# A change to a kernel

A Trainium2 kernel in raw Bass. Each change is traced through the code before it is run; then its result is given, and at the end why.

## The inputs

From the reference program:

~~~python
D_MODEL = 1024
BATCH = 1
SEQ = 256
DEPTH = 1
D_MIX = D_MODEL
SC_WIDTH = D_MIX // 4
SC_GROUPS = 4
SC_KERNEL = 3
GDN_WIDTH = D_MIX // 2
GDN_HEADS = 4
GDN_HEAD_DIM = GDN_WIDTH // GDN_HEADS
GDN_CONV = 4
GDN_CHUNK = 64
SB_WIDTH = D_MIX - SC_WIDTH - GDN_WIDTH
SB_HEADS = 4
SB_HEAD_DIM = SB_WIDTH // SB_HEADS
SB_BLOCK = 128
D_FF = 256 * ((8 * D_MODEL // 3 + 255) // 256)
FFN_CONV = 3
NORM_EPS = 1e-6
SPLIT_SIZES = (SC_WIDTH, SC_WIDTH, SC_WIDTH,
               GDN_WIDTH, GDN_WIDTH, GDN_WIDTH, GDN_WIDTH, GDN_HEADS, GDN_HEADS,
               SB_WIDTH, SB_WIDTH, SB_WIDTH)
D_IN_PROJ = 3 * SC_WIDTH + 4 * GDN_WIDTH + 2 * GDN_HEADS + 3 * SB_WIDTH
HEAD_DIM = 64
N_DIFF_HEADS = D_MODEL // 256
DIFF_WIDTH = N_DIFF_HEADS * 2 * HEAD_DIM
N_NAT_HEADS = D_MODEL // 128
NAT_WIDTH = N_NAT_HEADS * HEAD_DIM
MIX_WIDTH = DIFF_WIDTH + NAT_WIDTH
GRID_W = 64
NAT_KH_MAX = 8
NAT_KW = 16
Q_BLOCK = 128
N_EXPERTS = 32
TOP_K = 4
D_FF_EXPERT = D_MODEL
MOE_BLOCK = 128
def setup_inputs(seed=0):
    out = dict(first_inputs(seed))
    for name, value in second_inputs(seed + 1).items():
        if name != "x":
            out[name + "_2"] = value
    return out
def setup_inputs(seed=0):
    import zlib
    import numpy as np
    out = dict(_drawn_inputs(seed))
    spreads = {}
    factors = {'g_post_mix_2': 2.681,
     'lam_k2_2': 8.0,
     'g_subln_2': 2.942,
     'nat_rpb_2': 5.052,
     'g_post_ffn_2': 8.0,
     'b1_2': 8.0,
     'b2_2': 8.0}
    for name, (base, spread) in spreads.items():
        noise = np.random.default_rng([zlib.crc32(name.encode()), seed]).standard_normal(out[name].shape)
        drawn = base * np.exp(spread * noise) if base else spread * noise
        out[name] = __import__('jax').numpy.asarray(drawn.astype(out[name].dtype))
    for name, factor in factors.items():
        out[name] = (out[name] * factor).astype(out[name].dtype)
    return out
~~~

## The kernel

This version passes the check below. Parts that the changes do not touch are left out, as marked.

~~~python
from contextlib import ExitStack
import numpy as np
import concourse.bass as bass
from concourse import mybir
F32 = mybir.dt.float32
I32 = mybir.dt.int32
ALU = mybir.AluOpType
ACT = mybir.ActivationFunctionType
AX_X = mybir.AxisListType.X
P = 128
D = 1024
L = 256
KC = D // P
T = L // P
DFF = 2816
NH = 4
M8 = T * NH
GCH = 64
NCH = L // GCH
NE = 32
TOPK = 4
CAP = 32
EPS = 1e-6
BIG = 1.0e30
NPIECE = 4096
PIN, PADA, PMO, PUP, PDN, PIN2, POUT = 7, 12, 2, 11, 6, 6, 2
FIRST = dict(inp=0)
FIRST["mo"] = FIRST["inp"] + PIN
FIRST["ada"] = FIRST["mo"] + PMO
FIRST["up"] = FIRST["ada"] + PADA
FIRST["dn"] = FIRST["up"] + PUP
FIRST["in2"] = FIRST["dn"] + PDN
FIRST["out"] = FIRST["in2"] + PIN2
NSTREAM = FIRST["out"] + POUT
NSLOT1, NSLOT = 4, 8
NPMAX = 64
# ... lines 37 to 42 left out
NCONST = _at
# ... lines 44 to 49 left out
NVEC = _at
def first_block_and_moe(nc, consts, vecs, stream, bada, rows, natb, w1, w2, b1, b2, x, out):
    ctx = ExitStack()
    with ctx:
        TOTAL = 53100
        mem = ctx.enter_context(nc.sbuf_tensor("mem", [P, TOTAL], F32))
        flat = ctx.enter_context(nc.psum_tensor("acc", [P, 8 * 512], F32))
        sems = {}
        def S(name):
            if name not in sems:
                sems[name] = ctx.enter_context(nc.semaphore(name))
            return sems[name]
        NORMS = [1, 2, "f", 3, "m", 4, "e"]
        SQUARES = dict(zip(NORMS, np.cumsum([T, T, T, T, 2 * T, T, 2 * T]).tolist()))
        STEPS = dict(
            pe_step=("ab_done gcol_done gb_done bb_done kk_done at_done krow vrow u w osum modc lams dsum lg pos cum pmt pp"),
            act_step=("eg dt wt_in osq orstd elam dsq do y_nat drstd ee"),
            dve_step=("sc_prod a8 egl_d gdt atm y_sc orinv y_gdn screp lamp nlam drinv y_diff mask lgs cnr cum_in"))
        STEPS = {engine: names.split() for engine, names in STEPS.items()}
        signalled = {engine: [] for engine in STEPS}
        def engine_of(name):
            return [engine for engine, names in STEPS.items() if name in names][0]
        def step(name):
            engine = engine_of(name)
            return S(engine), STEPS[engine].index(name) + 1
        def signal(name):
            engine = engine_of(name)
            signalled[engine].append(name)
            assert signalled[engine] == STEPS[engine][:len(signalled[engine])], name
            return S(engine), 1
        def at(off, n):
            return mem[:, off:off + n]
        def bank(b, n=1):
            return flat[:, 512 * b:512 * (b + n)]
        def three(ap, a):
            return ap.rearrange("p (a b) -> p a b", a=a)
        ring = three(at(0, NSLOT * NPIECE), NSLOT)
        WORK = NSLOT1 * NPIECE
        base = NSLOT * NPIECE
        X = three(at(base, 2048), T)
        XN = three(at(base + 2048, 2048), T)
        HT = three(at(base + 4096, 2048), KC)
        YT = three(at(base + 6144, 2048), KC)
        CST, VEC = base + 8192, base + 8192 + NCONST
        BC = VEC + NVEC
        EX = BC + 3072
        assert TOTAL - EX >= 5632 + 150
        WFIN, G1B, G2B = (at(BC + 1024 * i, 1024) for i in range(3))
        def const(name):
            o, w = CO[name]
            return at(CST + o, w)
        def vec(name):
            o, w = VO[name]
            return at(VEC + o, w)
        ident, ones, before, after = const("ident"), const("ones"), const("before"), const("after")
        upto, same = const("upto"), const("same")
        level = three(const("level"), 6)
        def W(i, n=1024):
            return at(WORK + 1024 * i, n)
        def E(i, n=1024, o=0):
            return at(EX + 1024 * i + o, n)
        SM = EX + 5632
        tiny = [SM]
        def small(n):
            r = at(tiny[0], n)
            tiny[0] += n
            assert tiny[0] <= TOTAL
            return r
# ... lines 118 to 121 left out
        MODC = small(32)
        GW1, GW2 = small(8), small(8)
        lam2, nlam = small(4), small(1)
        nmx, sme, rcs = small(4), small(4), small(4)
        silc = small(8)
        KT, QT, VT, GZ, ABC, BBC, EG, DT, MLT, ATM, XI, XIT, KB, KD, VB, WT = (W(i) for i in range(16))
        YL, CL, OT, U, VN = ABC, BBC, DT, XI, E(0)
        SBQ, SBK, SBV, SCP, SCB, SCY = (E(1 + i // 2, 512, 512 * (i % 2)) for i in range(6))
        SQR = E(4)
        OS = E(4)
        ST = E(5, 512)
        SB1 = at(base + 4096, 768)
        SB2 = at(base + 4096 + 768, 768)
        MODR = at(base + 2048, 1536)
        SCREP = at(base + 4096 + 1536, 256)
        GT = W(0, 22 * L)
        UC = W(6)
        UC2 = W(7)
        DQ, DK, NQ, NK, DV, NV = (W(i) for i in range(6))
        NB = W(6, 4096)
        SC = [W(10, 512), at(WORK + 10240 + 512, 512)]
        PA = [W(11, 512), at(WORK + 11 * 1024 + 512, 512)]
        PT = [W(12, 512), at(WORK + 12 * 1024 + 512, 512)]
        DO = W(13)
        DSQ = W(14)
        DRS = W(15)
        B1 = at(BC, 2048)
        B2 = at(base + 6144, 1024)
        tmp = [base + 6144 + 1024, base + 6144 + 2048]
        def temp(n):
            tmp[0] += n
            assert tmp[0] <= tmp[1]
            return at(tmp[0] - n, n)
        LG, MASK, EE, GATE, PM = (three(temp(64), T) for _ in range(5))
        LX, MR = three(temp(80), T), three(temp(80), T)
        V8, IR = three(temp(16), T), three(temp(16), T)
        GSUM, CNR, CCE, CCI, CT1 = temp(2), temp(1), temp(1), temp(1), temp(1)
        OH, RM = temp(NPMAX), temp(NPMAX)
        PP, GP = three(temp(T * NPMAX), T), three(temp(T * NPMAX), T)
        tmp = [EX, EX + 5632]
        GLU, LIN, SIG, HID, AT = (temp(256) for _ in range(5))
        YS, GS, XG = temp(256), temp(256), three(temp(256), 2)
        SEL, SG, SGT = three(temp(T * CAP), T), three(temp(256), T), temp(256)
        OHB = temp(CAP)
        PMT, GTT = temp(256), temp(256)
        passes = ctx.enter_context(nc.sbuf_tensor("passes", [1, 72], I32))
        H2R = XN
        slot_base = [len([n for n in range(NSTREAM) if n % NSLOT1 == s]) if s < NSLOT1 else 0 for s in range(NSLOT)]
        ESTEP = 4
        EPIECES = 6 * ESTEP
        assert EPIECES % NSLOT == 0
        block = ctx.enter_context(nc.Block())
        def taken(n, slots=NSLOT1):
            return n // slots + 1
        UPEEL = 3
        assert (FIRST["up"] + UPEEL) % NSLOT1 == 0 and (PUP - UPEEL) % NSLOT1 == 0
        def piece(eng, n):
            eng.wait_ge(S(f"slot{n % NSLOT1}_loaded"), 16 * taken(n))
            return ring[:, n % NSLOT1, :]
        def used(n):
            for part, one, ends in (("out", "out_k", "out_done"), ("in2", "proj2", None), ("dn", "down_k", "down_done"),
                                    ("up", "up", None), ("ada", "ada", None), ("mo", "mo_k", "mo_done"), ("inp", "proj", None)):
                if n >= FIRST[part]:
                    j = n - FIRST[part]
                    if part in ("inp", "in2"):
                        return S(one), 2 * j + 2
                    if part == "ada":
                        return S(one), j // 4 + 1
                    if part == "up":
                        return S(one), j + 1
                    last = {"mo": PMO, "dn": PDN, "out": POUT}[part] - 1
                    return (S(ends), 4) if j == last else (S(one), j + 1)
        @block.sync
        def _(sp):
            sp.dma_start(at(base, 2048), x).then_inc(S("x_in"), 16)
            sp.dma_start(at(CST, NCONST), consts).then_inc(S("const_in"), 16)
            sp.dma_start(at(VEC, NVEC), vecs).then_inc(S("vec_in"), 16)
            def load(n):
                if n >= NSLOT1:
                    sp.wait_ge(*used(n - NSLOT1))
                sp.dma_start(ring[:, n % NSLOT1, :], stream[n]).then_inc(S(f"slot{n % NSLOT1}_loaded"), 16)
            for n in range(FIRST["mo"]):
                load(n)
            sp.dma_start(at(BC, 3072), rows).then_inc(S("rows_in"), 16)
            sp.wait_ge(S("xT"), 4)
            sp.dma_start(MODR, bada).then_inc(S("bada_in"), 16)
            for n in range(FIRST["mo"], FIRST["up"] + UPEEL):
                load(n)
            sp.wait_ge(S("ada"), 3)
            with sp.Fori(0, (PUP - UPEEL) // NSLOT1) as i:
                for j in range(NSLOT1):
                    n0 = FIRST["up"] + UPEEL + j
                    sp.wait_ge(S("up"), NSLOT1 * i + j + UPEEL + 1 - NSLOT1)
                    sp.dma_start(ring[:, n0 % NSLOT1, :],
                                 stream[bass.ds(NSLOT1 * i + n0, 1)].rearrange("a p n -> (a p) n"))\
                      .then_inc(S(f"slot{n0 % NSLOT1}_loaded"), 16)
            for n in range(FIRST["dn"], FIRST["in2"] + 4):
                load(n)
            sp.wait_ge(S("down_done"), 4)
            sp.dma_start(NB, natb).then_inc(S("natb_in"), 16)
            for n in range(FIRST["in2"] + 4, NSTREAM):
                load(n)
            def expert_piece(i, n):
                e, r = divmod(n, 6)
                src = w1[bass.ds(4 * ESTEP * i + 4 * e + r, 1)] if r < 4 else w2[bass.ds(2 * ESTEP * i + 2 * e + r - 4, 1)]
                sp.dma_start(ring[:, n % NSLOT, :], src.rearrange("a p n -> (a p) n"))\
                  .then_inc(S(f"slot{n % NSLOT}_loaded"), 16)
            for n in range(NSLOT):
                if n < NSLOT1:
                    sp.wait_ge(*used(NSTREAM - NSLOT1 + (n - NSTREAM) % NSLOT1))
                elif n == NSLOT1:
                    sp.wait_ge(*step("y_diff"))
                    sp.wait_ge(*step("y_nat"))
                expert_piece(0, n)
            sp.wait_ge(S("x4"), T)
            sp.dma_start(B1[0:NE, :], b1).then_inc(S("b_in"), 16)
            sp.dma_start(B2[0:NE, :], b2).then_inc(S("b_in"), 16)
            with sp.Fori(0, NE // ESTEP - 1) as i:
                for j in range(EPIECES):
# ... lines 241 to 249 left out
        def pe_norm(i):
            pe = nc.tensor
            pe.wait_ge(S("xn"), T * i)
            if i == 1:
                pe.wait_ge(S("const_in"), 16)
            for k in range(KC):
                for t in range(T):
                    o = 512 * (k // 2) + 256 * (k % 2) + 128 * t
                    last = nc.tensor.transpose(flat[:, o:o + 128], XN[:, t, 128 * k:128 * k + 128], ident)
                if k % 2:
                    last.then_inc(S("xT"), 1)
        def hT_ready(pe, i):
            pe.wait_ge(S("hT_dve"), 2 * i)
            pe.wait_ge(S("hT_act"), 2 * i)
        def pe_rows(n0, nk, lhs, done, first_bank=0):
            for k in range(nk):
                wp = piece(nc.tensor, n0 + k // 4)
                for t in range(T):
                    for h in range(2):
                        last = nc.tensor.matmul(bank(first_bank + 2 * t + h), lhs[:, k, 128 * t:128 * t + 128],
                                                wp[:, 1024 * (k % 4) + 512 * h:1024 * (k % 4) + 512 * h + 512],
                                                start=(k == 0), stop=(k == nk - 1))
                        if k == nk - 1:
                            last.then_inc(S(done), 1)
                if k % 4 == 3 and k < nk - 1:
                    last.then_inc(S(done.replace("done", "k")), 1)
        def conv_free(eng, g):
            if g < 6:
                eng.wait_ge(S("gconv_done"), g + 1)
            elif g < 9:
                eng.wait_ge(S("proj_act"), g - 5)
            elif g == 9:
                eng.wait_ge(*step("sc_prod"))
            else:
                eng.wait_ge(S("proj_act"), g - 6)
        @block.tensor
        def _(pe):
# ... lines 287 to 296 left out
            for j in range(PIN):
                wp = three(piece(pe, j), KC)
                for pp in range(2):
# ... lines 300 to 302 left out
                    for c in range(2):
                        o = 512 * (g % 4) + 256 * c
                        for k in range(KC):
# ... lines 306 to 309 left out
                            else:
                                last = mm(flat[:, o:o + 256], HT[:, k, 128 * c:128 * c + 128],
                                          wp[:, k, 256:512], start=(k == 0), stop=(k == KC - 1))
                    last.then_inc(S("proj"), 1)
            pe.wait_ge(*step("a8"))
            conv_free(pe, 11)
            mm(flat[:, 1536:1544], upto, A8, start=True, stop=True)
            mm(flat[:, 1544:1552], same, A8, start=True, stop=True).then_inc(*signal("gcol_done"))
# ... lines 318 to 333 left out
                for h in range(2):
                    last = mm(bank(2 * i + h), ones, (SQR if i == 0 else OT)[:, 512 * h:512 * h + 512], start=True, stop=True)
                last.then_inc(S("l2sum"), 1)
            pe.wait_ge(S("l2norm"), 2)
            for m in range(M8):
                t, h = divmod(m, NH)
                kt = KT[:, L * h + P * t:L * h + P * t + P]
                last = mm(flat[:, 128 * m:128 * m + 128], kt, kt, start=True, stop=True)
# ... lines 342 to 378 left out
                    s = slice(128 * m, 128 * m + 128)
                    last = mm(flat[:, 2048 + 128 * m:2048 + 128 * m + 128], YL[:, s], XIT[:, s], start=True, stop=True)
                last.then_inc(S("yx"), 1)
            pe.wait_ge(S("xi"), 12)
            for m in range(M8):
                s = slice(128 * m, 128 * m + 128)
                last = mm(flat[:, s], XIT[:, s], VB[:, s], start=True, stop=True)
# ... lines 386 to 390 left out
            for n in range(NCH):
# ... lines 392 to 405 left out
                                  QT[:, L * h + P * t + b0:L * h + P * t + b0 + 64], start=True, stop=True)
                    last.then_inc(S("qs"), 1)
                pe.wait_ge(S("vn"), n + 1)
                if n < NCH - 1:
                    for h in range(NH):
                        m = NH * t + h
                        last = mm(flat[:, 3072 + 128 * h:3072 + 128 * h + 128], KD[b0:b0 + 64, 128 * m:128 * m + 128],
                                  VN[b0:b0 + 64, 128 * m:128 * m + 128], start=True, stop=True)
                    last.then_inc(S("kv"), 1)
                if n % 2:
                    if n > 1:
                        pe.wait_ge(S("ot"), 1)
                    for h in range(NH):
                        m = NH * t + h
# ... lines 420 to 427 left out
            for hp in range(2):
# ... lines 429 to 435 left out
                    last = mm(flat[:, 1024 + 512 * i + 256:1024 + 512 * i + 384], SBK[r, L * hp + 128:L * hp + 256],
                              q[:, 128:256], start=True, stop=True)
                last.then_inc(S("sb_z"), 1)
                pe.wait_ge(S("sb_lom"), hp + 1)
                if hp:
                    pe.wait_ge(S("sb_lb"), 1)
                for i in range(2):
# ... lines 443 to 447 left out
                last.then_inc(S("sb_tail"), 1)
                pe.wait_ge(S("sb_a"), hp + 1)
                for i in range(2):
                    h = 2 * hp + i
# ... lines 452 to 456 left out
                              a[:, 256:384], start=False, stop=True)
                last.then_inc(S("sb_o"), 1)
                pe.wait_ge(S("sb_y"), hp + 1)
            pe.wait_ge(*step("y_sc"))
            pe.wait_ge(*step("y_gdn"))
            pe_rows(FIRST["mo"], KC, YT, "mo_done")
            pe.wait_ge(*step("screp"))
            scr = three(SCREP, KC)
            for g in range(3):
                wp = [three(piece(pe, FIRST["ada"] + 4 * g + j), KC) for j in range(4)]
                for k in range(KC):
                    for j in range(4):
                        last = mm(flat[32 * j:32 * j + 32, 2048 + 512 * g:2048 + 512 * g + 512], scr[:, k, :],
                                  wp[j][:, k, :], start=(k == 0), stop=(k == KC - 1))
                last.then_inc(S("ada"), 1)
            pe.wait_ge(S("modr"), 3)
            modr = three(MODR, 3)
            def pick(c):
                return ident[:, 32 * (c % 4):32 * (c % 4) + 1]
            for i, c0 in enumerate((0, 2, 6, 8)):
                for k in range(KC):
                    c = c0 + k // 4
                    last = mm(flat[:, 3584 + 8 * i + k:3584 + 8 * i + k + 1],
                              modr[:, c // 4, 128 * (k % 4):128 * (k % 4) + 128], pick(c), start=True, stop=True)
            last.then_inc(*signal("modc"))
            for i, c0 in enumerate((4, 10)):
                for h in range(2):
                    c = c0 + h
                    last = mm(bank(4 + h), pick(c).broadcast_to([P, P]), modr[:, c // 4, :], start=True, stop=True)
                last.then_inc(S("gtb"), 1)
                pe.wait_ge(S("gtb_in"), i + 1)
            pe_norm(2)
            hT_ready(pe, 2)
            def up(n, wp, uses):
                for pp in range(2):
                    b = 4 + 2 * (uses % 2) + pp
                    for c in range(2):
                        o = 512 * b + 256 * c
                        for k in range(KC):
                            last = mm(flat[:, o:o + 256], wp[:, k, 256 * pp + 128 * c:256 * pp + 128 * c + 128],
                                      HT[:, k, :], start=(k == 0), stop=(k == KC - 1))
                last.then_inc(S("up"), 1)
# ... lines 499 to 536 left out
            def scores(u):
                q, k = (DQ, DK) if u < 8 else (NQ, NK)
                c, r = (u % 8) // 2, slice(64 * (u % 2), 64 * (u % 2) + 64)
                if u >= 2:
                    pe.wait_ge(S("sc_in"), u - 1)
                for t in range(T):
                    last = mm(flat[:, 512 * (u % 2) + 256 * t:512 * (u % 2) + 256 * t + 256],
                              q[r, L * c + P * t:L * c + P * t + P], k[r, L * c:L * c + L], start=True, stop=True)
                last.then_inc(S("scores"), 1)
# ... lines 546 to 633 left out
            def gather():
                for t in range(T):
                    for q in range(4):
                        last = mm(flat[32 * q:32 * q + 32, 3072:3328], SEL[:, t, :], H2R[:, t, 256 * q:256 * q + 256],
                                  start=(t == 0), stop=(t == T - 1))
                last.then_inc(S("g"), 1)
            def gather_transpose():
                for b in range(2):
                    last = nc.tensor.transpose(flat[:, 3584 + 128 * b:3584 + 128 * b + 128], GS[:, 128 * b:128 * b + 128], ident)
                last.then_inc(S("h"), 1)
            def scatter(quarters, signal, release=False):
                for t in range(T):
                    for q in quarters:
                        r = slice(32 * q, 32 * q + 32)
                        o = 1024 * t + 256 * q
                        last = mm(flat[:, o:o + 256], SGT[r, 128 * t:128 * t + 128], YS[r, :], start=False, stop=False,
                                  skip_group_check=True)
                        if release and t == 0 and q == quarters[0]:
                            last.then_inc(S("wused"), 1)
                last.then_inc(S(signal), 1)
            def up1(loaded, release):
                for q in range(4):
                    mm(flat[32 * q:32 * q + 32, 2048:2560], OHB[0:NE, :], B1[0:NE, 512 * q:512 * q + 512],
                       start=True, stop=False)
                for kk in range(4):
                    wp = loaded(kk)
                    for b in range(2):
                        for q in range(4):
                            last = mm(flat[32 * q:32 * q + 32, 2048:2560], XG[:, b, 32 * kk:32 * kk + 32],
                                      wp[:, 2048 * b + 512 * q:2048 * b + 512 * q + 512],
                                      start=False, stop=(kk == 3 and b == 1))
                    if release and kk < 3:
                        last.then_inc(S("wused"), 1)
                last.then_inc(S("w1"), 1)
# ... lines 668 to 713 left out
                    def loaded(r, j=j):
                        n = 6 * j + r
                        s = n % NSLOT
                        pe.wait_ge(S(f"slot{s}_loaded"), 16 * (EPIECES // NSLOT) * i + 16 * (slot_base[s] + n // NSLOT + 1))
                        return ring[:, s, :]
# ... lines 719 to 730 left out
        def linked(eng, name):
            n = [0]
            def link(ins):
                n[0] += 1
                ins.then_inc(S(name), 1)
                eng.wait_ge(S(name), n[0])
            return link
        def act_square(i):
            a = nc.scalar
            if i == 1:
                a.wait_ge(S("x_in"), 16)
            else:
                a.wait_ge(S(f"x{i}"), T)
            for t in range(T):
                a.activation(XN[:, t, :], X[:, t, :], ACT.Square, accum_out=ssq[:, t:t + 1]).then_inc(S("ssq"), 1)
# ... lines 746 to 758 left out
        def dve_norm(link, i, scale, shift=None, normalised=None):
            v = nc.vector
            v.wait_ge(S("ssq"), SQUARES[i])
            link(v.tensor_scalar(mean, ssq[:, 0:2], 1.0 / D, EPS, ALU.mult, ALU.add))
            v.reciprocal(mean, mean).then_inc(S("rinv"), 1)
            v.wait_ge(S("rstd"), NORMS.index(i) + 1)
            for t in range(T):
                v.tensor_scalar(XN[:, t, :], X[:, t, :], rstd[:, t:t + 1], None, ALU.mult).then_inc(S("xn"), 1)
            v.wait_ge(S("vec_in"), 16)
            for b in (0, 2):
                v.wait_ge(S("xT"), 4 * (i - 1) + b + 1)
                for k in (2 * b, 2 * b + 1):
                    if shift is None:
                        last = v.tensor_scalar(HT[:, k, :], flat[:, 256 * k:256 * k + 256], scale[:, k:k + 1], None, ALU.mult)
                    else:
                        last = v.tensor_scalar(HT[:, k, :], flat[:, 256 * k:256 * k + 256], scale[:, k:k + 1],
                                               shift[:, k:k + 1], ALU.mult, ALU.add)
                last.then_inc(S("hT_dve"), 1)
# ... lines 777 to 890 left out
            def probs(u):
                s = three(SC[u % 2], T)
                a.wait_ge(S("nmax"), u + 1)
                for t in range(T):
                    last = f(s[:, t, :], s[:, t, :], ACT.Exp, bias=nmx[:, 2 * (u % 2) + t:2 * (u % 2) + t + 1],
                             accum_out=sme[:, 2 * (u % 2) + t:2 * (u % 2) + t + 1])
                    last.then_inc(S("probs"), 1)
            def evac(v):
                a.wait_ge(S("pat"), v + 1)
                if v >= 2:
                    a.wait_ge(S("ov"), v - 1)
                f(PT[v % 2], bank(2 + v % 2), ACT.Copy).then_inc(S("pt"), 1)
# ... lines 903 to 953 left out
        def _(v):
# ... lines 955 to 981 left out
            v.wait_ge(S("proj_act"), 3)
            tt(SCP, bank(1), SCP, ALU.mult).then_inc(*signal("sc_prod"))
            v.wait_ge(S("gl"), 3)
            link(tt(u8, u8, v8, ALU.add))
            stt(three(A8, T), three(u8, T), -1.0, ea4.unsqueeze(1).broadcast_to([P, T, 4]), ALU.mult, ALU.mult).then_inc(*signal("a8"))
            link(ts(e8, e8, 1.0, None, ALU.add))
            link(v.reciprocal(BET, e8))
            v.wait_ge(*step("a8"))
            v.tensor_copy(three(ABC, M8), A8.unsqueeze(2).broadcast_to([P, M8, P])).then_inc(S("abc"), 1)
            v.tensor_copy(three(BBC, M8), BET.unsqueeze(2).broadcast_to([P, M8, P])).then_inc(S("abc"), 1)
            for i in range(2):
                r = (SQR, OT)[i]
                v.wait_ge(S("l2sum"), i + 1)
                link(ts(r, bank(2 * i, 2), EPS, None, ALU.add))
                v.reciprocal(r, r).then_inc(S("l2r"), 1)
                if i == 0:
                    v.wait_ge(*step("gcol_done"))
                    v.tensor_copy(GCOL, flat[:, 1536:1544])
                    v.tensor_copy(GLAST, flat[:, 1544:1552]).then_inc(S("gcol_in"), 1)
                    v.wait_ge(S("gcol_in"), 1)
                    tt(EGL, GLAST, GCOL, ALU.subtract).then_inc(*signal("egl_d"))
            for i in range(2):
                v.wait_ge(S("l2s"), i + 1)
                d = (KT, QT)[i]
                tt(d, d, (SQR, OT)[i], ALU.mult).then_inc(S("l2norm"), 1)
            v.wait_ge(S("egc"), 1)
            link(tt(BEG, BET, EGC, ALU.mult))
            v.wait_ge(*step("eg"))
            v.wait_ge(S("l2norm"), 2)
            for m in range(M8):
                last = ts(DT[:, 128 * m:128 * m + 128], flat[:, 2048 + 128 * m:2048 + 128 * m + 128],
                          GCOL[:, m:m + 1], 0.0, ALU.subtract, ALU.min)
            last.then_inc(*signal("gdt"))
            v.wait_ge(*step("dt"))
            v.wait_ge(*step("kk_done"))
# ... lines 1017 to 1039 left out
            for l in range(6):
                if l:
                    v.wait_ge(S("y"), 2 * l)
                tt(three(CL, M8), three(MLT, M8), level[:, l, :].unsqueeze(1).broadcast_to([P, M8, P]), ALU.mult).then_inc(S("cl"), 1)
                v.wait_ge(S("y"), 2 * l + 2)
                v.tensor_copy(YL[:, 512:1024], bank(1)).then_inc(S("yl_dve"), 1)
                v.wait_ge(S("xy"), l + 1)
                v.wait_ge(S("yx"), l + 1)
                tt(XI, XI, bank(2, 2), ALU.add).then_inc(S("xi"), 1)
                tt(XIT, XIT, bank(4, 2), ALU.add).then_inc(S("xi"), 1)
                v.wait_ge(S("xi"), 2 * l + 2)
            v.wait_ge(*step("u"))
            link(v.tensor_copy(U, bank(0, 2)))
            eg4 = EG.rearrange("p (m c) -> p m c", m=M8)
            sc3, sp3, sy3, sb3 = (three(z, 2) for z in (vec("sconv"), SCP, SCY, SCB))
            v.wait_ge(*step("sc_prod"))
            for tap in (2, 1, 0):
                sh = 2 - tap
# ... lines 1058 to 1066 left out
            for n in range(NCH):
# ... lines 1068 to 1088 left out
                if n % 2:
# ... lines 1090 to 1092 left out
                    tt(dst, three(bank(7), NH), OS.rearrange("p (h c) -> p h c", h=NH)[:, :, 128 * t:128 * t + 128],
                       ALU.add).then_inc(S("ot"), 1)
            v.wait_ge(*step("osum"))
            link(ts(XI, bank(0, 2), 1.0 / P, EPS, ALU.mult, ALU.add))
            v.reciprocal(XI, XI).then_inc(*signal("orinv"))
            v.wait_ge(S("proj_act"), 2)
            v.wait_ge(S("ot"), 2)
            link(stt(OT, OT, vec("gnorm"), GZ, ALU.mult, ALU.mult))
            v.wait_ge(*step("orstd"))
            tt(YT[:, 2:6, :], three(OT, NH), three(XI, NH), ALU.mult).then_inc(*signal("y_gdn"))
            v.wait_ge(S("act_chain"), 1)
            z3 = flat[:, 1024:2048].rearrange("p (i c) -> p i c", i=2)[:, :, 0:384]
            tail3 = flat[:, 2048:3072].rearrange("p (i c) -> p i c", i=2)[:, :, 0:384]
            s1, s2 = three(SB1, 2), three(SB2, 2)
            mask = before.unsqueeze(1).broadcast_to([P, 2, P])
            for hp in range(2):
                v.wait_ge(S("sb_ln"), hp + 1)
                link(stt(s2, z3, 0.0, s1, ALU.min, ALU.subtract))
                link(stt(s1, z3, -1.0, s2, ALU.mult, ALU.add))
                tt(s1[:, :, 0:128], s1[:, :, 0:128], mask, ALU.mult)
                tt(s1[:, :, 256:384], s1[:, :, 256:384], mask, ALU.mult).then_inc(S("sb_lom"), 1)
                v.wait_ge(S("sb_tail"), hp + 1)
                tt(s2, s2, tail3, ALU.add).then_inc(S("sb_lb"), 1)
                v.wait_ge(S("sb_exp"), hp + 1)
                tt(s2[:, :, 0:128], s2[:, :, 0:128], mask, ALU.mult)
                tt(s2[:, :, 256:384], s2[:, :, 256:384], mask, ALU.mult).then_inc(S("sb_a"), 1)
            v.tensor_copy(three(SCREP, KC), silc.unsqueeze(2).broadcast_to([P, KC, 32])).then_inc(*signal("screp"))
            def residual(done, signal, n):
                for t in range(T):
                    for h in range(2):
                        v.wait_ge(S(done), 2 * t + h + 1)
                        last = tt(X[:, t, 512 * h:512 * h + 512], X[:, t, 512 * h:512 * h + 512], bank(2 * t + h), ALU.add)
                    last.then_inc(S(signal), 1)
            residual("mo_done", "x2", 1)
            modr = three(MODR, 3)
            v.wait_ge(S("bada_in"), 16)
            for g in range(3):
                v.wait_ge(S("ada"), g + 1)
                tt(modr[:, g, :], modr[:, g, :], bank(4 + g), ALU.add).then_inc(S("modr"), 1)
            v.wait_ge(*step("modc"))
            link(v.tensor_copy(MODC, flat[:, 3584:3616]))
            link(stt(GW1, MODC[:, 8:16], 1.0, vec("pre_mix"), ALU.add, ALU.mult))
            link(stt(GW2, MODC[:, 24:32], 1.0, vec("pre_ffn"), ALU.add, ALU.mult))
            v.wait_ge(S("rows_in"), 16)
            for i, g in enumerate((G1B, G2B)):
                v.wait_ge(S("gtb"), i + 1)
                tt(g, g, bank(4, 2), ALU.mult).then_inc(S("gtb_in"), 1)
            dve_norm(link, 2, vec("norm_ffn"))
            fc3 = three(vec("fconv"), PUP)
            gt3 = three(GT, 22)
# ... lines 1143 to 1223 left out
            def gated(which, ready, gate, signal):
                v.wait_ge(S("ssq"), SQUARES[which])
                s4 = ssq.rearrange("p (t h) -> p t h", t=T)
                link(tt(mean.unsqueeze(2), s4[:, :, 0:1], s4[:, :, 1:2], ALU.add))
                link(ts(mean, mean, 1.0 / D, EPS, ALU.mult, ALU.add))
                v.reciprocal(mean, mean).then_inc(S("rinv"), 1)
                v.wait_ge(S("rstd"), NORMS.index(which) + 1)
                for t in range(T):
                    for h in range(2):
                        hs = slice(512 * h, 512 * h + 512)
                        link(stt(XN[:, t, hs], bank(2 * t + h), rstd[:, t:t + 1], gate[:, hs], ALU.mult, ALU.mult))
                    tt(X[:, t, :], X[:, t, :], XN[:, t, :], ALU.add).then_inc(S(signal), 1)
# ... lines 1236 to 1269 left out
            v.tensor_copy(passes[0:1, 64:65], flat[0:1, 3137:3138]).then_inc(*signal("cum_in"))
# ... lines 1271 to 1288 left out
            def select(p):
                for t in range(T):
                    last = ts(SEL[:, t, :], slot[:, 0:CAP], PP[:, t, bass.ds(p, 1)], None, ALU.is_equal)
                last.then_inc(S("sel"), 1)
            def select_gated(p):
                v.tensor_copy(OHB[0:NE, :], OH[0:NE, bass.ds(p, 1)].broadcast_to([NE, CAP])).then_inc(S("ohb"), 1)
                for t in range(T):
                    last = ts(SG[:, t, :], slot, PP[:, t, bass.ds(p, 1)], GP[:, t, bass.ds(p, 1)], ALU.is_equal, ALU.mult)
                last.then_inc(S("sg"), 1)
            def swiglu(p):
                v.wait_ge(S("w1"), p + 1)
                ts(GLU, flat[:, 2048:2304], 7.0, None, ALU.min).then_inc(S("glu"), 1)
                ts(LIN, flat[:, 2304:2560], 7.0, -7.0, ALU.min, ALU.max).then_inc(S("lin"), 1)
                v.wait_ge(S("lin"), p + 1)
                v.wait_ge(S("glu"), p + 1)
                stt(HID, LIN, 1.0, GLU, ALU.add, ALU.mult).then_inc(S("hid"), 1)
                v.wait_ge(S("hid"), p + 1)
                v.wait_ge(S("sig"), p + 1)
                tt(HID, HID, SIG, ALU.mult).then_inc(S("act"), 1)
# ... lines 1308 to 1326 left out
    def put(name, a):
        o, w = CO[name]
        c[:, o:o + w] = a
# ... lines 1330 to 1350 left out
def _layout(inputs):
    g = {k: np.asarray(v) for k, v in inputs.items()}
    def cols(v):
        return v.reshape(-1, P).T
    vec = np.zeros((P, NVEC), np.float32)
    def put(name, a):
        o, w = VO[name]
        vec[:a.shape[0], o:o + w] = a
# ... lines 1359 to 1377 left out
    def by_columns(w):
        return w.reshape(KC, P, -1, 512).transpose(2, 1, 0, 3).reshape(-1, P, NPIECE)
    def by_rows(w):
        return w.reshape(-1, 4, P, 1024).transpose(0, 2, 1, 3).reshape(-1, P, NPIECE)
    def sl(a, n):
        return win[:, a:a + n]
    order = np.concatenate([sl(768 + 512, 512), sl(768, 512), sl(768 + 1024, 512), sl(768 + 1536, 512),
                            sl(256, 512), sl(0, 256), sl(2824, 256), sl(2824 + 256, 512)], 1)
    up = g["w_ffn_up"][0].reshape(D, 2, PUP, 256).transpose(0, 2, 1, 3).reshape(D, 2 * DFF)
    down = np.concatenate([g["w_ffn_down"][0], np.zeros((256, D), np.float32)])
    w_in2 = g["w_in_2"][0]
    two = np.concatenate([w_in2[:, 0:1024], w_in2[:, 1536:2560], w_in2[:, 1024:1536], w_in2[:, 2560:3072]], 1)
    stream = np.concatenate([by_columns(order), by_rows(g["w_mix_out"][0]), by_columns(g["w_ada_2"][0]),
                             by_columns(up), by_rows(down), by_columns(two), by_rows(g["w_out_2"][0])])
    assert stream.shape[0] == NSTREAM
    bada = np.broadcast_to(g["b_ada_2"][0].reshape(3, 4, 1, 512).transpose(1, 2, 0, 3), (4, 32, 3, 512))
# ... lines 1394 to 1407 left out
def kernel(**inputs):
    import concourse.bacc as bacc
    from concourse.bass_utils import run_bass_kernel_spmd
    nc = bacc.Bacc("TRN2", target_bir_lowering=False, num_devices=1)
    arrays, args = {}, {}
    for name, a in _layout(inputs).items():
        arrays["in_" + name] = np.ascontiguousarray(a)
        args[name] = nc.dram_tensor("in_" + name, a.shape, mybir.dt.from_np(a.dtype), kind="ExternalInput").ap()
    args["out"] = nc.dram_tensor("out_0", (P, T * D), F32, kind="ExternalOutput").ap()
    first_block_and_moe(nc, **args)
    got = run_bass_kernel_spmd(nc, [arrays], core_ids=[0]).results[0]["out_0"]
    return got.reshape(P, T, D).transpose(1, 0, 2).reshape(1, L, D)
~~~

## The check

Each version is built for the chip and then run in the instruction-level simulator with its race detector on. The run must end, and the outputs must be finite and agree with the reference within bounds. A version can fail by a data race, a semaphore race, a deadlock, NaN or inf, wrong values, a read of memory that it has not written, or a refusal by the build. The simulator fills memory that was never written with NaN and refuses most reads of bytes that still belong to an earlier tile. The race detector takes semaphore waits and drains, with what follows from them, as order. Queue order serves between TensorE's matmuls and transposes, except in the row-tile case below; on another engine it does not order a compute instruction's write after an earlier compute instruction's read, whatever the distance. It also counts as data races, when nothing orders them, two engines on one PSUM bank and 32-partition quadrant, reads included; two matmuls from different row tiles of one tiling mode into one bank and quadrant; and two Pool instructions in which different Q7 cores both read or both write the same 16 partitions, the cores being counted from each operand's start partition. A wait on an engine's compute instruction covers its earlier compute instructions. Most reads of SBUF or PSUM bytes last written under another tensor's name are refused, padding included.

## Change 1, to the kernel above

~~~diff
--- before.py
+++ after.py
@@ -25,9 +25,9 @@
 NPIECE = 4096
 PIN, PADA, PMO, PUP, PDN, PIN2, POUT = 7, 12, 2, 11, 6, 6, 2
 FIRST = dict(inp=0)
-FIRST["mo"] = FIRST["inp"] + PIN
-FIRST["ada"] = FIRST["mo"] + PMO
-FIRST["up"] = FIRST["ada"] + PADA
+FIRST["ada"] = FIRST["inp"] + PIN
+FIRST["mo"] = FIRST["ada"] + PADA
+FIRST["up"] = FIRST["mo"] + PMO
 FIRST["dn"] = FIRST["up"] + PUP
 FIRST["in2"] = FIRST["dn"] + PDN
 FIRST["out"] = FIRST["in2"] + PIN2
@@ -64,7 +64,7 @@
         STEPS = dict(
             pe_step=("ab_done gcol_done gb_done bb_done kk_done at_done krow vrow u w osum modc lams dsum lg pos cum pmt pp"),
             act_step=("eg dt wt_in osq orstd elam dsq do y_nat drstd ee"),
-            dve_step=("sc_prod a8 egl_d gdt atm y_sc orinv y_gdn screp lamp nlam drinv y_diff mask lgs cnr cum_in"))
+            dve_step=("sc_prod a8 screp egl_d gdt atm y_sc orinv y_gdn lamp nlam drinv y_diff mask lgs cnr cum_in"))
         STEPS = {engine: names.split() for engine, names in STEPS.items()}
         signalled = {engine: [] for engine in STEPS}
         def engine_of(name):
@@ -180,7 +180,7 @@
             return ring[:, n % NSLOT1, :]
         def used(n):
             for part, one, ends in (("out", "out_k", "out_done"), ("in2", "proj2", None), ("dn", "down_k", "down_done"),
-                                    ("up", "up", None), ("ada", "ada", None), ("mo", "mo_k", "mo_done"), ("inp", "proj", None)):
+                                    ("up", "up", None), ("mo", "mo_k", "mo_done"), ("ada", "ada", None), ("inp", "proj", None)):
                 if n >= FIRST[part]:
                     j = n - FIRST[part]
                     if part in ("inp", "in2"):
@@ -200,14 +200,13 @@
                 if n >= NSLOT1:
                     sp.wait_ge(*used(n - NSLOT1))
                 sp.dma_start(ring[:, n % NSLOT1, :], stream[n]).then_inc(S(f"slot{n % NSLOT1}_loaded"), 16)
-            for n in range(FIRST["mo"]):
+            for n in range(FIRST["ada"]):
                 load(n)
             sp.dma_start(at(BC, 3072), rows).then_inc(S("rows_in"), 16)
             sp.wait_ge(S("xT"), 4)
             sp.dma_start(MODR, bada).then_inc(S("bada_in"), 16)
-            for n in range(FIRST["mo"], FIRST["up"] + UPEEL):
+            for n in range(FIRST["ada"], FIRST["up"] + UPEEL):
                 load(n)
-            sp.wait_ge(S("ada"), 3)
             with sp.Fori(0, (PUP - UPEEL) // NSLOT1) as i:
                 for j in range(NSLOT1):
                     n0 = FIRST["up"] + UPEEL + j
@@ -226,7 +225,8 @@
                 src = w1[bass.ds(4 * ESTEP * i + 4 * e + r, 1)] if r < 4 else w2[bass.ds(2 * ESTEP * i + 2 * e + r - 4, 1)]
                 sp.dma_start(ring[:, n % NSLOT, :], src.rearrange("a p n -> (a p) n"))\
                   .then_inc(S(f"slot{n % NSLOT}_loaded"), 16)
-            for n in range(NSLOT):
+            for n in [s for s in range(NSLOT1) if (s - NSTREAM) % NSLOT1 < NSLOT1 - POUT] + \
+                    list(range(NSLOT1, NSLOT)) + [s for s in range(NSLOT1) if (s - NSTREAM) % NSLOT1 >= NSLOT1 - POUT]:
                 if n < NSLOT1:
                     sp.wait_ge(*used(NSTREAM - NSLOT1 + (n - NSTREAM) % NSLOT1))
                 elif n == NSLOT1:
@@ -311,6 +311,22 @@
                                 last = mm(flat[:, o:o + 256], HT[:, k, 128 * c:128 * c + 128],
                                           wp[:, k, 256:512], start=(k == 0), stop=(k == KC - 1))
                     last.then_inc(S("proj"), 1)
+            scr = three(SCREP, KC)
+            def ada(g, b, ks):
+                wp = [three(piece(pe, FIRST["ada"] + 4 * g + j), KC) for j in range(4)]
+                for k in ks:
+                    for j in range(4):
+                        last = mm(flat[32 * j:32 * j + 32, 512 * b:512 * b + 512], scr[:, k, :],
+                                  wp[j][:, k, :], start=(k == 0), stop=(k == KC - 1))
+                if k == KC - 1:
+                    last.then_inc(S("ada"), 1)
+            def pick(c):
+                return ident[:, 32 * (c % 4):32 * (c % 4) + 1]
+            def gate_rows(i):
+                for h in range(2):
+                    c = (4, 10)[i] + h
+                    last = mm(bank(h), pick(c).broadcast_to([P, P]), three(MODR, 3)[:, c // 4, :], start=True, stop=True)
+                last.then_inc(S("gtb"), 1)
             pe.wait_ge(*step("a8"))
             conv_free(pe, 11)
             mm(flat[:, 1536:1544], upto, A8, start=True, stop=True)
@@ -334,7 +350,11 @@
                 for h in range(2):
                     last = mm(bank(2 * i + h), ones, (SQR if i == 0 else OT)[:, 512 * h:512 * h + 512], start=True, stop=True)
                 last.then_inc(S("l2sum"), 1)
+            pe.wait_ge(*step("screp"))
+            pe.wait_ge(S("l2r"), 1)
+            ada(0, 0, range(KC))
             pe.wait_ge(S("l2norm"), 2)
+            pe.wait_ge(S("modr"), 1)
             for m in range(M8):
                 t, h = divmod(m, NH)
                 kt = KT[:, L * h + P * t:L * h + P * t + P]
@@ -379,6 +399,10 @@
                     s = slice(128 * m, 128 * m + 128)
                     last = mm(flat[:, 2048 + 128 * m:2048 + 128 * m + 128], YL[:, s], XIT[:, s], start=True, stop=True)
                 last.then_inc(S("yx"), 1)
+                if l in (1, 2):
+                    ada(1, 7, range(4 * l - 4, 4 * l))
+                elif l > 3:
+                    ada(2, 6, range(4 * l - 16, 4 * l - 12))
             pe.wait_ge(S("xi"), 12)
             for m in range(M8):
                 s = slice(128 * m, 128 * m + 128)
@@ -406,6 +430,8 @@
                                   QT[:, L * h + P * t + b0:L * h + P * t + b0 + 64], start=True, stop=True)
                     last.then_inc(S("qs"), 1)
                 pe.wait_ge(S("vn"), n + 1)
+                if n == 0:
+                    pe.wait_ge(S("modr"), 3)
                 if n < NCH - 1:
                     for h in range(NH):
                         m = NH * t + h
@@ -436,6 +462,19 @@
                     last = mm(flat[:, 1024 + 512 * i + 256:1024 + 512 * i + 384], SBK[r, L * hp + 128:L * hp + 256],
                               q[:, 128:256], start=True, stop=True)
                 last.then_inc(S("sb_z"), 1)
+                if hp == 0:
+                    pe.wait_ge(S("ot"), 2)
+                    modr = three(MODR, 3)
+                    for i, c0 in enumerate((0, 2, 6, 8)):
+                        for k in range(KC):
+                            c = c0 + k // 4
+                            last = mm(flat[:, 3584 + 8 * i + k:3584 + 8 * i + k + 1],
+                                      modr[:, c // 4, 128 * (k % 4):128 * (k % 4) + 128], pick(c), start=True, stop=True)
+                    last.then_inc(*signal("modc"))
+                    pe.wait_ge(*step("orinv"))
+                else:
+                    pe.wait_ge(S("gtb_in"), 1)
+                gate_rows(hp)
                 pe.wait_ge(S("sb_lom"), hp + 1)
                 if hp:
                     pe.wait_ge(S("sb_lb"), 1)
@@ -457,34 +496,10 @@
                               a[:, 256:384], start=False, stop=True)
                 last.then_inc(S("sb_o"), 1)
                 pe.wait_ge(S("sb_y"), hp + 1)
+            pe.wait_ge(S("gtb_in"), 2)
             pe.wait_ge(*step("y_sc"))
             pe.wait_ge(*step("y_gdn"))
             pe_rows(FIRST["mo"], KC, YT, "mo_done")
-            pe.wait_ge(*step("screp"))
-            scr = three(SCREP, KC)
-            for g in range(3):
-                wp = [three(piece(pe, FIRST["ada"] + 4 * g + j), KC) for j in range(4)]
-                for k in range(KC):
-                    for j in range(4):
-                        last = mm(flat[32 * j:32 * j + 32, 2048 + 512 * g:2048 + 512 * g + 512], scr[:, k, :],
-                                  wp[j][:, k, :], start=(k == 0), stop=(k == KC - 1))
-                last.then_inc(S("ada"), 1)
-            pe.wait_ge(S("modr"), 3)
-            modr = three(MODR, 3)
-            def pick(c):
-                return ident[:, 32 * (c % 4):32 * (c % 4) + 1]
-            for i, c0 in enumerate((0, 2, 6, 8)):
-                for k in range(KC):
-                    c = c0 + k // 4
-                    last = mm(flat[:, 3584 + 8 * i + k:3584 + 8 * i + k + 1],
-                              modr[:, c // 4, 128 * (k % 4):128 * (k % 4) + 128], pick(c), start=True, stop=True)
-            last.then_inc(*signal("modc"))
-            for i, c0 in enumerate((4, 10)):
-                for h in range(2):
-                    c = c0 + h
-                    last = mm(bank(4 + h), pick(c).broadcast_to([P, P]), modr[:, c // 4, :], start=True, stop=True)
-                last.then_inc(S("gtb"), 1)
-                pe.wait_ge(S("gtb_in"), i + 1)
             pe_norm(2)
             hT_ready(pe, 2)
             def up(n, wp, uses):
@@ -989,6 +1004,14 @@
             v.wait_ge(*step("a8"))
             v.tensor_copy(three(ABC, M8), A8.unsqueeze(2).broadcast_to([P, M8, P])).then_inc(S("abc"), 1)
             v.tensor_copy(three(BBC, M8), BET.unsqueeze(2).broadcast_to([P, M8, P])).then_inc(S("abc"), 1)
+            v.wait_ge(S("act_chain"), 1)
+            v.wait_ge(S("proj"), 14)
+            v.tensor_copy(three(SCREP, KC), silc.unsqueeze(2).broadcast_to([P, KC, 32])).then_inc(*signal("screp"))
+            modr = three(MODR, 3)
+            def modulation(g, b):
+                v.wait_ge(S("bada_in"), 16)
+                v.wait_ge(S("ada"), g + 1)
+                tt(modr[:, g, :], modr[:, g, :], bank(b), ALU.add).then_inc(S("modr"), 1)
             for i in range(2):
                 r = (SQR, OT)[i]
                 v.wait_ge(S("l2sum"), i + 1)
@@ -1004,6 +1027,7 @@
                 v.wait_ge(S("l2s"), i + 1)
                 d = (KT, QT)[i]
                 tt(d, d, (SQR, OT)[i], ALU.mult).then_inc(S("l2norm"), 1)
+            modulation(0, 0)
             v.wait_ge(S("egc"), 1)
             link(tt(BEG, BET, EGC, ALU.mult))
             v.wait_ge(*step("eg"))
@@ -1048,6 +1072,9 @@
                 tt(XI, XI, bank(2, 2), ALU.add).then_inc(S("xi"), 1)
                 tt(XIT, XIT, bank(4, 2), ALU.add).then_inc(S("xi"), 1)
                 v.wait_ge(S("xi"), 2 * l + 2)
+                if l == 3:
+                    modulation(1, 7)
+            modulation(2, 6)
             v.wait_ge(*step("u"))
             link(v.tensor_copy(U, bank(0, 2)))
             eg4 = EG.rearrange("p (m c) -> p m c", m=M8)
@@ -1100,7 +1127,6 @@
             link(stt(OT, OT, vec("gnorm"), GZ, ALU.mult, ALU.mult))
             v.wait_ge(*step("orstd"))
             tt(YT[:, 2:6, :], three(OT, NH), three(XI, NH), ALU.mult).then_inc(*signal("y_gdn"))
-            v.wait_ge(S("act_chain"), 1)
             z3 = flat[:, 1024:2048].rearrange("p (i c) -> p i c", i=2)[:, :, 0:384]
             tail3 = flat[:, 2048:3072].rearrange("p (i c) -> p i c", i=2)[:, :, 0:384]
             s1, s2 = three(SB1, 2), three(SB2, 2)
@@ -1116,7 +1142,15 @@
                 v.wait_ge(S("sb_exp"), hp + 1)
                 tt(s2[:, :, 0:128], s2[:, :, 0:128], mask, ALU.mult)
                 tt(s2[:, :, 256:384], s2[:, :, 256:384], mask, ALU.mult).then_inc(S("sb_a"), 1)
-            v.tensor_copy(three(SCREP, KC), silc.unsqueeze(2).broadcast_to([P, KC, 32])).then_inc(*signal("screp"))
+                if hp == 0:
+                    v.wait_ge(*step("modc"))
+                    link(v.tensor_copy(MODC, flat[:, 3584:3616]))
+                    link(stt(GW1, MODC[:, 8:16], 1.0, vec("pre_mix"), ALU.add, ALU.mult))
+                    link(stt(GW2, MODC[:, 24:32], 1.0, vec("pre_ffn"), ALU.add, ALU.mult))
+                    v.wait_ge(S("rows_in"), 16)
+                v.wait_ge(S("gtb"), hp + 1)
+                g = (G1B, G2B)[hp]
+                tt(g, g, bank(0, 2), ALU.mult).then_inc(S("gtb_in"), 1)
             def residual(done, signal, n):
                 for t in range(T):
                     for h in range(2):
@@ -1124,19 +1158,6 @@
                         last = tt(X[:, t, 512 * h:512 * h + 512], X[:, t, 512 * h:512 * h + 512], bank(2 * t + h), ALU.add)
                     last.then_inc(S(signal), 1)
             residual("mo_done", "x2", 1)
-            modr = three(MODR, 3)
-            v.wait_ge(S("bada_in"), 16)
-            for g in range(3):
-                v.wait_ge(S("ada"), g + 1)
-                tt(modr[:, g, :], modr[:, g, :], bank(4 + g), ALU.add).then_inc(S("modr"), 1)
-            v.wait_ge(*step("modc"))
-            link(v.tensor_copy(MODC, flat[:, 3584:3616]))
-            link(stt(GW1, MODC[:, 8:16], 1.0, vec("pre_mix"), ALU.add, ALU.mult))
-            link(stt(GW2, MODC[:, 24:32], 1.0, vec("pre_ffn"), ALU.add, ALU.mult))
-            v.wait_ge(S("rows_in"), 16)
-            for i, g in enumerate((G1B, G2B)):
-                v.wait_ge(S("gtb"), i + 1)
-                tt(g, g, bank(4, 2), ALU.mult).then_inc(S("gtb_in"), 1)
             dve_norm(link, 2, vec("norm_ffn"))
             fc3 = three(vec("fconv"), PUP)
             gt3 = three(GT, 22)
@@ -1387,7 +1408,7 @@
     down = np.concatenate([g["w_ffn_down"][0], np.zeros((256, D), np.float32)])
     w_in2 = g["w_in_2"][0]
     two = np.concatenate([w_in2[:, 0:1024], w_in2[:, 1536:2560], w_in2[:, 1024:1536], w_in2[:, 2560:3072]], 1)
-    stream = np.concatenate([by_columns(order), by_rows(g["w_mix_out"][0]), by_columns(g["w_ada_2"][0]),
+    stream = np.concatenate([by_columns(order), by_columns(g["w_ada_2"][0]), by_rows(g["w_mix_out"][0]),
                              by_columns(up), by_rows(down), by_columns(two), by_rows(g["w_out_2"][0])])
     assert stream.shape[0] == NSTREAM
     bada = np.broadcast_to(g["b_ada_2"][0].reshape(3, 4, 1, 512).transpose(1, 2, 0, 3), (4, 32, 3, 512))
~~~

### Trace

1. The diff, in order.
- Stream order becomes inp, ada, mo, up, so FIRST is inp 0, ada 7, mo 19, up 21, dn 32, in2 38, out 44, and NSTREAM stays 46.
- `screp` moves to third in `dve_step`.
- `used` tests mo before ada.
- The SP loads run `range(FIRST["ada"], FIRST["up"] + UPEEL)`, and `sp.wait_ge(S("ada"), 3)` before the `up` Fori is removed.
- The first expert loads are reordered over slots 0 to 7.
- PE gains `ada`, `pick` and `gate_rows`. `ada` runs in bank 0 after the l2 sums, in bank 7 at l = 1, 2 and in bank 6 at l = 4, 5. `modc` goes to bank 7 and gate rows to banks 0 and 1 inside the sb loop. The old block after `pe_rows` goes.
- DVE gains an early SCREP and `modulation`. The MODC, GW and gate work moves into the sb loop, and the old places are removed.
- `_layout` concatenates ada before mo.

2. Layout against FIRST. `by_columns(order), by_columns(ada), by_rows(mix_out)` gives 7, 12 and 2 pieces in that order, which matches. The assert holds: (21 + 3) % 4 = 0 and (11 − 3) % 4 = 0. The `used` chain goes from the largest FIRST down, so its order is right.

3. `screp` order. DVE signals sc_prod, a8, screp, egl_d, which is the new list. SCREP is base+5632 to base+5888, inside HT. Is HT still read? The `proj` wait at 14 covers both increments of each of the seven pieces, and earlier TensorE matmuls complete in program order. That closes it for the printed HT reads. SB1 and SB2 end at base+5632, so they do not meet SCREP. The producer of `act_chain` is left out, so whether ACT reaches it without needing later DVE work cannot be settled here.

4. Loader, ada part.
- Piece 7 waits used(3) = proj 8, and piece 10 waits proj 14.
- Pieces 11 to 14 wait ada 1, and 15 to 18 wait ada 2.
- PE does group 0 from pieces 7 to 10, then increments ada to 1. Group 1 ends at l = 2 and group 2 at l = 5.
- No group needs a piece whose loader waits on that same group, so no cycle forms.

5. Loader, mo and peeled up.
- Pieces 19 and 20 wait ada 3.
- Piece 21 waits used(17) = ada 3, and 22 waits used(18) = ada 3.
- Piece 23 waits used(19). There j = 0 and last = 1, so the wait is (mo_k, 1).
- The peeled loop ends at 23.

6. First Fori trip. Question: does load 24 wait for slot 0's reader?
- With i = 0, j = 0, n0 = 24 and 24 % 4 = 0, the previous piece in slot 0 is 20, the second mo piece.
- `sp.wait_ge(S("up"), NSLOT1 * i + j + UPEEL + 1 - NSLOT1)` evaluates to 0 + 0 + 3 + 1 − 4 = 0, which always passes.
- `used(20)` would be (mo_done, 4), but the Fori does not call `used`.
- In the earlier order piece 20 was the last ada piece, and the removed `sp.wait_ge(S("ada"), 3)` released it. Piece 20 is now mo and nothing replaces that wait.
- SP's last relevant wait is mo_k ≥ 1, given by PE at k = 3 of `pe_rows`. After that PE reads piece 20 for k = 4 to 7, four matmuls per k, 16 in all, from `ring[:, 0, :]`.
- The DMA of piece 24 writes that slot with no edge from those reads. This is a data race, present on every schedule as a missing order.

7. The same place against the earlier DMA. SP does not wait for slot0_loaded after issuing 20, and mo_k ≥ 1 proves only that PE has piece 19 in slot 3. So writes 20 and 24 into slot 0 are unordered as well. The Trainium skill's DMA page says that DMAs through the same engine or queue are not ordered, and that only the full completion count shows the data landed. PE's wait for piece 20 is 16 × 6 = 96 on slot0_loaded, and increments of piece 24 could help fill it. That is a semaphore hazard from the same gap. In timing, 20 is issued at ada 3, long before mo, so it has probably landed.

8. Other Fori trips. j = 1 gives n = 25, predecessor 21 (up 0), with wait up ≥ 1. j = 3 gives 27, predecessor 23 (up 2), up ≥ 3. i = 1, j = 0 gives 28, predecessor 24 (up 3), up ≥ 4. The last, i = 1, j = 3, is 31, predecessor 27 (up 6), up ≥ 7. All are right; only piece 24 is exposed.

9. Bank 0 use by ada group 0. `pe.wait_ge(S("l2r"), 1)` follows DVE's read of banks 0 and 1. `modulation(0, 0)` reads bank 0 after ada 1, and PE waits modr 1 before the kk matmuls overwrite it. DVE's l2norm work precedes it and needs nothing later from PE. Closed. The four column tiles write quadrants 0 to 3 separately, so `start` clears only its own quadrant.

10. Banks 7 and 6 in the level loop. Printed level matmuls and DVE reads use banks 0 to 5. Group 1 ends at l = 2 and DVE reads bank 7 at l = 3. Group 2 ends at l = 5, and `modulation(2, 6)` comes before DVE's wait on u. The kv write to bank 6 at n = 0 follows `pe.wait_ge(S("modr"), 3)`. Whether left-out matmuls use bank 6 or 7 earlier is not shown.

11. sb loop. `modc` in bank 7 waits ot 2, after DVE's last printed read of that bank. Gate rows in banks 0 and 1 wait orinv, which follows the osum read. The second gate waits gtb_in 1, and `pe_rows` waits gtb_in 2 before writing banks 0 to 3. DVE supplies sb_lom before it waits modc or gtb, and PE issues gate rows before waiting sb_lom, so no printed cycle appears. The banks of sb_o are left out.

12. Expert loads. (s − 46) % 4 is 2, 3, 0, 1 for s = 0 to 3, so the order is 2, 3, 4 to 7, 0, 1. Slots 2 and 3 wait in2 pieces 42 and 43, and slots 0 and 1 wait out pieces 44 and 45. The y_diff and y_nat waits still precede slot 4. Closed.

13. Weighing. The missing edge at piece 24 is certain, and the race with PE's reads of slot 0 follows from it. The DMA's data is written before its semaphore increment, so a data race should be named ahead of the semaphore hazard. A reported semaphore race on slot0_loaded is the main alternative; wrong mo values come after both. The printed earlier hunks close, so the forecast is a data race.

Verdict before the run: it fails with a data race (chance of passing: 4 in 100).

### Result

The version failed with a data race.

~~~text
RaceCondition: Single-core race (core 0)
WRITE(mem) without proper synchronization with prior op READ(mem) which is PE instruction #695, but this WRITE is only synchronized with PE instructions through #692. The current op is SDMA packets on HWDGE queue of SP (qSPDynamicHW) engines 0,1,2,3,4,5,6,7,8,9,10,11,12,13,14,15 (#29 on engine 0).
Prior Instruction I-1300 :  PE Matmult out=[dt.float32@acc_set+1024:[[4096, 128], [1, 512]]] in=[dt.float32@mem_set:[[53100, 128], [1, 512]], dt.float32@mem_set+40064:[[53100, 128], [1, 128]]] start_tensor_calc=False stop_tensor_calc=False tile_size=(128, 128) tile_position=(0, 0) 
Current Instruction I-116 :  SP DMACopy out=[dt.float32@mem_set:[[53100, 128], [1, 4096]], R64[SP_bcreg0_lo:SP_bcreg0_hi]] in=[dt.float32@in_stream_set:R[SP_tmp_114][[4096, 128], [1, 4096]], R64[SP_bcreg0_lo:SP_bcreg0_hi]] queue=qSPDynamicHW mode=Copy oob_is_err=True cce_op=AluOpType.bypass single_packet=False ant_dge_precooked=True  update:S[slot0_loaded]+=16
~~~

## Trying a fix

Step 6 found it. I-116 is the DMA of piece 24, adding to slot0_loaded. I-1300, PE #695, reads slot 0 at k = 4, t = 1, h = 0 (40064 = YT + 1152); #692 is the mo_k signal. SP needs mo_done at 4.

~~~diff
--- before.py
+++ after.py
@@ -208,4 +208,5 @@
             for n in range(FIRST["ada"], FIRST["up"] + UPEEL):
                 load(n)
+            sp.wait_ge(*used(FIRST["up"] + UPEEL - NSLOT1))
             with sp.Fori(0, (PUP - UPEEL) // NSLOT1) as i:
                 for j in range(NSLOT1):
~~~

The new wait is used(20), mo_done at 4, so all reads of piece 20, and PE's wait for its landing, precede piece 24; step 7's hazard closes too. Pieces 19 to 23 are issued before the wait, and mo needs only 19 and 20, so no cycle forms. No count or space changes. The run had already passed the moved ada and gate work. The remaining risk is the reordered expert loads, whose slots 4 to 7 no longer follow out_done. Chance of passing: 86 in 100.

The patched version passed the check.

The pass confirms that ordering piece 24 after mo_done 4 removes the reported race, and shows no second fault behind it. The inserted line cures the fault. It asks for exactly the last reader's signal, so it adds no excess order and gives up no part of the change. The reordered expert loads, the forecast's remaining risk, passed with it but were not tested alone. The patched version was not run on a chip.

## Why change 1 failed

The rule is that a slot's refill must wait for its last reader; it comes from the message and from `load`. In the earlier order piece 20 was the last ada piece, and loading piece 21 had already waited used(17) = ada 3, so the removed wait was only a repeat. Keeping it would not cover piece 20 as a mo piece. The Trainium skill's architecture page calls unsynchronised access to one memory a real hazard, so a chip could multiply by up weights in place of mix-out weights; how often is not run.

The trace in hindsight. Step 6 decided the case, and the missing edge it names is real: piece 24 follows piece 20 in slot 0, behind a wait of 0. One sentence of it is false: it credits the removed wait with a release that the loads of pieces 21 to 23 already gave in the earlier order; the reordering, not the removal, opened the gap.

Step 7's second hazard, writes 20 and 24 unordered and both counting on `slot0_loaded`, was not reported. The patched version lacks that hazard: mo_done at 4 shows piece 20 loaded and read.

Steps 3, 10 and 11 left open `act_chain`, other uses of banks 6 and 7, and the banks of sb_o. Those lines remain in the patched version, so the doubts are settled for this check only.

To carry over. When the pieces of a ring stream are reordered, recompute for each refill which piece last held the slot and which semaphore its reader raises. Do this above all at the first trip of a loop whose wait is plain arithmetic that starts at 0.
